# A change to a kernel

A Trainium2 kernel in raw Bass for eight cores. Each change is traced through the code before it is run; then its result is given, and at the end why.

## The inputs

From the reference program:

~~~python
D_MODEL = 1024
BATCH = 8
SEQ = 2048
DEPTH = 1
GRID_W = 64
CTX_LEN = 256
CONV_W = 512
CONV_K = 3
N_HEADS = 8
N_KV_HEADS = 2
HEAD_DIM = 64
ATT_W = N_HEADS * HEAD_DIM
KV_W = N_KV_HEADS * HEAD_DIM
WINDOW = 128
BLOCK = 128
ROPE_BASE = 10000.0
N_GROUPS = 4
EXPERTS_PER_GROUP = 8
N_EXPERTS = N_GROUPS * EXPERTS_PER_GROUP
TOP_K = 2
EXPERT_FF = 256
N_MOD = 6
NORM_EPS = 1e-6
NEG_INF = -1e30
IN_SIZES = (CONV_W, CONV_W, CONV_W, ATT_W, KV_W, KV_W, D_MODEL, D_MODEL)
IN_COLS = sum(IN_SIZES)
KV_OFF = 3 * CONV_W + ATT_W
kernel_name = 'hybrid_shortconv_swa_hmoe_dit_block'
def setup_inputs(seed: int = 0) -> dict:
    key = jax.random.key(seed)
    ks = jax.random.split(key, 24)
    f32 = jnp.float32
    D = D_MODEL
    def nrm(k, shape, scale):
        return jax.random.normal(k, shape, f32) * scale
    return {
        'x': nrm(ks[0], (BATCH, SEQ, D), 1.0),
        'c': nrm(ks[1], (BATCH, D), 1.0),
        'ctx': nrm(ks[2], (BATCH, CTX_LEN, D), 1.0),
        'c_ctx': nrm(ks[3], (D,), 1.0),
        'w_ada': nrm(ks[4], (DEPTH, D, N_MOD * D), 0.5 * D ** -0.5),
        'b_ada': nrm(ks[5], (DEPTH, N_MOD * D), 0.02),
        'norm1_g': 1.0 + nrm(ks[6], (DEPTH, D), 0.01),
        'w_in': nrm(ks[7], (DEPTH, D, IN_COLS), D ** -0.5),
        'w_conv': nrm(ks[8], (DEPTH, CONV_K, CONV_W), CONV_K ** -0.5),
        'b_conv': nrm(ks[9], (DEPTH, CONV_W), 0.02),
        'w_a': nrm(ks[10], (DEPTH, CONV_W, D), CONV_W ** -0.5),
        'w_b': nrm(ks[11], (DEPTH, ATT_W, D), ATT_W ** -0.5),
        'sink': nrm(ks[12], (DEPTH, N_HEADS), 0.5),
        'w_o': nrm(ks[13], (DEPTH, D, D), D ** -0.5),
        'norm2_g': 1.0 + nrm(ks[14], (DEPTH, D), 0.01),
        'w_group': nrm(ks[15], (DEPTH, D, N_GROUPS), D ** -0.5),
        'b_group': nrm(ks[16], (DEPTH, N_GROUPS), 0.01),
        'w_router': nrm(ks[17], (DEPTH, D, N_EXPERTS), D ** -0.5),
        'b_router': nrm(ks[18], (DEPTH, N_EXPERTS), 0.01),
        'w_up': nrm(ks[19], (DEPTH, N_EXPERTS, D, 2 * EXPERT_FF), D ** -0.5),
        'w_down': nrm(ks[20], (DEPTH, N_EXPERTS, EXPERT_FF, D), EXPERT_FF ** -0.5),
        'final_g': 1.0 + nrm(ks[21], (D,), 0.01),
    }
~~~

## The kernel

This version passes the check below. Parts that the changes do not touch are left out, as marked.

~~~python
import heapq
from contextlib import ExitStack
import numpy as np
import concourse.bass as bass
import concourse.bacc as bacc
import concourse.mybir as mybir
from concourse.bass_utils import run_bass_kernel_spmd
F32 = mybir.dt.float32
BF16 = mybir.dt.bfloat16
I32 = mybir.dt.int32
ALU = mybir.AluOpType
AF = mybir.ActivationFunctionType
AX = mybir.AxisListType
L = 2048
CTX = 256
D = 1024
NE = 32
BIG = 1.0e30
CAP = 256
NDYN = 15
NBLK = NE + NDYN
NRING = 6
OOBV = 1 << 20
NRC = 352
SBW = 53200
WINDOW = 300
class Sched:
    ENGS = ("pe", "act", "dve", "pool", "sp")
    def __init__(self, nc, stack):
        self.nc = nc
        self.stack = stack
        self.ops = []
        self.esem = {e: stack.enter_context(nc.semaphore("sem_" + e)) for e in self.ENGS}
        self.dsems = {}
        self.lw = np.full(SBW, -1, dtype=np.int64)
        self.lr = {e: np.full(SBW, -1, dtype=np.int64) for e in self.ENGS}
        self.dreads = []
        self.res = {}
        self.cache = {}
    def _dsem(self, key):
        if key not in self.dsems:
            self.dsems[key] = self.stack.enter_context(self.nc.semaphore("dsem_%d" % len(self.dsems)))
        return self.dsems[key]
    def _where(self, a):
# ... lines 45 to 61 left out
        return None, got
    def _cost(self, eng, outs, dma, cost, fast):
        if dma is not None:
            return (0.9 if eng == "pool" else 0.1), (cost or 0.0)
# ... lines 66 to 77 left out
        return 0.12 + n / 900.0, 0.0
    def op(self, eng, fn, reads=(), writes=(), dma=None, cost=None, fast=False):
        oid = len(self.ops)
        deps = set()
        rd, wr = [], []
        for a in reads:
            k, c = self._where(a)
            if k is not None and k[0] == "psum":
                wr.append((k, c))
            else:
                rd.append((k, c))
        for a in writes:
            wr.append(self._where(a))
        for k, c in rd:
            if k is None:
                deps.update(np.unique(self.lw[c]).tolist())
            else:
                st = self.res.get(k)
                if st is not None and st[0] is not None:
                    deps.add(st[0])
        for k, c in wr:
            if k is None:
                deps.update(np.unique(self.lw[c]).tolist())
                for e in self.ENGS:
                    deps.update(np.unique(self.lr[e][c]).tolist())
                lo, hi = c[0], c[-1]
                for o, oc in self.dreads:
                    if oc[0] <= hi and oc[-1] >= lo and o not in deps and np.isin(oc, c, assume_unique=True).any():
                        deps.add(o)
            else:
                st = self.res.get(k)
                if st is not None:
                    if st[0] is not None:
                        deps.add(st[0])
                    deps.update(st[1])
        deps.discard(-1)
        self.ops.append(dict(eng=eng, fn=fn, deps=deps, dma=dma, sig=False, cost=self._cost(eng, writes, dma, cost, fast)))
        for k, c in rd:
            if k is None:
                if dma is not None:
                    self.dreads.append((oid, c))
                else:
                    self.lr[eng][c] = oid
            else:
                self.res.setdefault(k, [None, []])[1].append(oid)
        for k, c in wr:
            if k is None:
                self.lw[c] = oid
            else:
                self.res[k] = [oid, []]
        return oid
# ... lines 129 to 146 left out
        def finish(i, end):
            o = ops[i]
            o["end"] = end
            for s_ in succ[i]:
                same = ops[s_]["eng"] == o["eng"] and o["dma"] is None
                at[s_] = max(at[s_], end + (0.02 if same else lat))
                left[s_] -= 1
                if left[s_] == 0:
                    heapq.heappush(ev, (at[s_], 0, s_))
        def rates(t):
            act_ = [r for r in rings if rings[r][0] and rings[r][0][0][2] <= t + 1e-9]
            if len(act_) == 2:
                return {r: rings[r][1] for r in act_}
            return {r: 1.0 for r in act_}
# ... lines 161 to 179 left out
        def next_dma(t):
            best = None
            rt = rates(t)
            for r in rings:
                q = rings[r][0]
                if q:
                    c = t + q[0][1] / rt[r] if r in rt else q[0][2]
                    best = c if best is None else min(best, c)
            return best
# ... lines 189 to 279 left out
        def semof(k):
            return self.esem[k[1]] if k[0] == "e" else self._dsem(k[1])
# ... lines 282 to 291 left out
                def body(eng, lst=lst, fin=fin):
                    for waits, o in lst:
                        for k, v in waits:
                            eng.wait_ge(semof(k), v)
                        ins = o["fn"](eng)
                        if o["tick"] is not None:
                            k, v = o["tick"]
                            ins.then_inc(semof(k), 16 if k[0] == "d" else 1)
                    for k, v in fin:
                        eng.wait_ge(semof(k), v)
                getattr(block, handles[e])(body)
def weave(main, side):
    tm = float(sum(c for c, _ in main)) or 1.0
    ts = float(sum(c for c, _ in side)) or 1.0
    done_m, done_s, j = 0.0, 0.0, 0
    for c, f in main:
        while j < len(side) and done_s / ts <= done_m / tm:
            side[j][1]()
            done_s += side[j][0]
            j += 1
        f()
        done_m += c
    while j < len(side):
        side[j][1]()
        j += 1
def build_program():
    nc = bacc.Bacc("TRN2", target_bir_lowering=False)
    def DIN(n, s):
        return nc.dram_tensor(n, list(s), F32, kind="ExternalInput").ap()
# ... lines 321 to 331 left out
    hd_d = nc.dram_tensor("hd", [L, D], BF16).ap()
    yd_d = nc.dram_tensor("yd", [2 * L, D], BF16).ap()
    out_d = nc.dram_tensor("out", [L, D], F32, kind="ExternalOutput").ap()
    with ExitStack() as st:
        sb = st.enter_context(nc.sbuf_tensor("sb", [128, SBW], F32))
        ps = [st.enter_context(nc.psum_tensor("ps%d" % i, [128, 512], F32)) for i in range(8)]
        S = Sched(nc, st)
        def view(off, n, dt=F32):
            assert off % 4 == 0
            if dt == BF16:
                return sb[:, off // 4:(off + 2 * n) // 4].bitcast(BF16)
            v = sb[:, off // 4:off // 4 + n]
            return v if dt == F32 else v.bitcast(dt)
        top = [0]
        def alloc(nbytes):
            o = top[0]
            top[0] += nbytes
            assert top[0] <= SBW * 4, top[0]
            return o
        def const(n, dt=F32):
            es = 2 if dt == BF16 else 4
            return view(alloc(n * es), n, dt)
# ... lines 354 to 359 left out
        toki = [const(2 * n_, I32).rearrange("p (s n) -> p s n", n=n_) for n_ in (NE, NDYN)]
        eidi = const(2 * NDYN, I32); dsm = const(16); rb = const(432, BF16)
        HT0 = alloc(36864)
        HT = [view(HT0 + c * 8192, 4096, BF16).rearrange("p (k n) -> p k n", n=512) for c in range(4)]
        HT.append(view(HT0 + 32768, 2048, BF16).rearrange("p (k n) -> p k n", n=256))
        QO0 = alloc(16384)
        QO = [view(QO0 + c * 4096, 2048, BF16).rearrange("p (j n) -> p j n", n=512) for c in range(4)]
        UC0 = alloc(16400)
        UC = view(UC0, 8200, BF16).rearrange("p (j n) -> p j n", n=2050)
# ... lines 369 to 397 left out
        def slot(i, n=512):
            return view(wbytes[i], 4096, BF16).rearrange("p (k n) -> p k n", n=n)
        def slotf(i):
            return view(wbytes[i], 4096, BF16)
# ... lines 402 to 415 left out
        HX = HT0 + 32768
# ... lines 417 to 420 left out
        def x1t(t):
            c, i = divmod(t, 4)
            if i < 2:
                return view(HT0 + c * 8192 + i * 4096, 1024).rearrange("p (a n) -> p a n", n=256)
            if i == 2:
                return view(QO0 + c * 4096, 1024).rearrange("p (a n) -> p a n", n=256)
            return UCf[:, :, c * 256:(c + 1) * 256]
        def q4(a):
            return a.rearrange("p (a n) -> p a n", n=256)
        def nbytes(a):
            n = 4
            for _, k_ in [tuple(d) for d in a.ap]:
                n *= k_
            return n
        def gdma(out, in_, key, reads=(), also=()):
            S.op("pool", lambda e: e.dma_start(out=out, in_=in_), reads=reads, writes=[out] + list(also), dma=key, cost=nbytes(out) / 340e3)
        def sdma(out, in_, key, reads=(), also=()):
            S.op("sp", lambda e: e.dma_start(out=out, in_=in_), reads=reads, writes=[out] + list(also), dma=key, cost=nbytes(out) / 300e3)
        def mm(out, lst, reads):
            def fn(e):
                ins = None
                for (o, l, r, s0, s1) in lst:
                    ins = e.matmul(o, lhsT=l, rhs=r, start=s0, stop=s1)
                return ins
            us = 0.0
            for (o, l, r, s0, s1) in lst:
                n = 1
                for _, k_ in [tuple(d) for d in o.ap][1:]:
                    n *= k_
                us += max(n, 128) * (4 if r.dtype == F32 else 1) / 2350.0
            S.op("pe", fn, reads=reads, writes=[out], cost=us)
        def act(out, in_, func, scale=1.0, extra=(), accum=None):
            w = [out] + ([accum] if accum is not None else [])
            if accum is None:
                S.op("act", lambda e: e.activation(out=out, in_=in_, func=func, scale=scale), reads=[in_] + list(extra), writes=w)
            else:
                S.op("act", lambda e: e.activation(out=out, in_=in_, func=func, accum_out=accum), reads=[in_], writes=w)
        def tt(out, a, b, op, eng="dve"):
            S.op(eng, lambda e: e.tensor_tensor(out=out, in0=a, in1=b, op=op), reads=[a, b], writes=[out])
        def ttb(out, a, b, op, rd):
            S.op("dve", lambda e: e.tensor_tensor(out=out, in0=a, in1=b, op=op), reads=rd, writes=[out])
        def ts(out, a, s1, s2, o0, o1=None, rd=(), eng="dve"):
            if o1 is None:
                S.op(eng, lambda e: e.tensor_scalar(out=out, in0=a, scalar1=s1, scalar2=None, op0=o0), reads=[a] + list(rd), writes=[out])
            else:
                S.op(eng, lambda e: e.tensor_scalar(out=out, in0=a, scalar1=s1, scalar2=s2, op0=o0, op1=o1), reads=[a] + list(rd), writes=[out])
        def stt(out, a, s, b, o0, o1, rd=(), eng="dve"):
            S.op(eng, lambda e: e.scalar_tensor_tensor(out=out, in0=a, scalar=s, in1=b, op0=o0, op1=o1), reads=[a, b] + list(rd), writes=[out])
        def cpy(out, a, eng="dve"):
            S.op(eng, lambda e: e.tensor_copy(out=out, in_=a), reads=[a], writes=[out], fast=a.dtype == BF16)
        def recip(out, a):
            S.op("dve", lambda e: e.reciprocal(out=out, in_=a), reads=[a], writes=[out])
        pools = {}
        def setpool(name, banks):
            pools[name] = [list(banks), 0]
        def bank(name):
            p = pools[name]
            b = p[0][p[1] % len(p[0])]
            p[1] += 1
            return ps[b]
# ... lines 481 to 485 left out
        def x_load(t):
            src = x_d[t * 128:(t + 1) * 128, :] if t < 16 else ctx_d[(t - 16) * 128:(t - 15) * 128, :]
            sdma(xs[t % 6], src, ("xs", t % 6), also=[("xl", t)])
# ... lines 489 to 502 left out
        def late_loads():
            gdma(C2, c2_d, "c_c2", [("xl", 5)]); gdma(S2, s2_d, "c_s2", [("xl", 5)])
        def late_loads2():
            gdma(slotf(6), wsl_d[2], ("w", 6), [("xl", 13)])
        def late_loads3():
            gdma(slotf(7), wsl_d[3], ("w", 7), [("xl", 17)])
            gdma(m01, m01_d, "c_m01", [("xl", 17)])
            gdma(wrt.rearrange("p k n -> p (k n)"), wrt_d, "c_wrt", [("xl", 17)])
            gdma(rb, rb_d, "c_rb", [("xl", 17)])
# ... lines 512 to 536 left out
        def n1_sq(t):
            act(junk, xs[t % 6], AF.Square, accum=ss[:, t:t + 1])
        def rs_a(rs, s_):
            ts(rs, s_, 1.0 / D, 1e-6, ALU.mult, ALU.add)
            act(rs, rs, AF.Sqrt)
# ... lines 542 to 551 left out
            def fn(e):
                ins = None
                for k in range(8):
                    ins = e.transpose(psb[:, k * 128:(k + 1) * 128], x2[:, k * 128:(k + 1) * 128], identb)
                return ins
            S.op("pe", fn, reads=[x2, identb], writes=[b_[:]], cost=0.6)
            return b_
        def n1_copy(t, b_):
            src = b_[:, :].bitcast(BF16).rearrange("p (k n) -> p k n", n=128)
            cc_, tc = (t // 4, t % 4) if t < 16 else (4, t - 16)
            dst = HT[cc_][:, :, tc * 128:(tc + 1) * 128]
            if t % 2 == 0:
                act(dst, src, AF.Copy)
            else:
                cpy(dst, src)
        def n1_step(t):
            def f():
                n1_sq(t)
                rs_a(rstd[:, t:t + 1], ss[:, t:t + 1])
                recip(rstd[:, t:t + 1], rstd[:, t:t + 1])
                n1_copy(t, n1_apply(t))
            return f
        def cx_step(c, j):
            def f():
                w_ = cxw[j // 2]; jj = j % 2
                bA = bank("main"); bB = bank("main")
                mm(bA[:], [(bA[:], w_[:, k, 2 * jj * 128:(2 * jj + 1) * 128], HT[c][:, k, :], k == 0, k == 7) for k in range(8)],
                   [w_[:, :, 2 * jj * 128:(2 * jj + 1) * 128], HT[c]])
                mm(bB[:], [(bB[:], w_[:, k, (2 * jj + 1) * 128:(2 * jj + 2) * 128], HT[c][:, k, :], k == 0, k == 7) for k in range(8)],
                   [w_[:, :, (2 * jj + 1) * 128:(2 * jj + 2) * 128], HT[c]])
                act(tmpA[j % 2], bA[:], AF.Copy)
                tt(UC[:, j, 1 + c * 512:1 + (c + 1) * 512], bB[:], tmpA[j % 2], ALU.mult)
            return f
        _ru = [0]
        def proj_step(w_, c, dst):
            def f():
                i = _ru[0] % 2
                _ru[0] += 1
                bA = bank("main")
                mm(bA[:], [(bA[:], w_[:, k, :], HT[c][:, k, :], k == 0, k == 7) for k in range(8)], [w_, HT[c]])
                act(qr[i], bA[:], AF.Copy)
                bB = bank("main")
                mm(bB[:], [(bB[:], pmb, qr[i], True, True)], [pmb, qr[i]])
                cs = slice(c * 512, (c + 1) * 512)
                tt(tmpA[i], bA[:], C2[:, cs], ALU.mult)
                tt(tmpB[i], bB[:], S2[:, cs], ALU.mult)
                tt(dst, tmpA[i], tmpB[i], ALU.add)
            return f
        def v_step(tiles):
            def f():
                bV = bank("main")
                lst = []
                for i, t in enumerate(tiles):
                    h_ = HT[t // 4]; o = (t % 4) * 128
                    for k in range(8):
                        lst.append((bV[:, i * 128:(i + 1) * 128], h_[:, k, o:o + 128], kvw[:, k, 128:256], k == 0, k == 7))
                mm(bV[:], lst, [HT[tiles[0] // 4], kvw[:, :, 128:256]])
                n = len(tiles)
                src = bV[:, 0:n * 128].rearrange("p (t v d) -> p t v d", v=2, d=64)
                dst = Vx[:, tiles[0]:tiles[0] + n, :].rearrange("p t (v d) -> p t v d", d=65)[:, :, :, 0:64]
                act(dst, src, AF.Copy)
            return f
        for t in range(4):
            n1_step(t)()
        late_loads()
        for pc in (0, 2049):
            v_ = UC[:, :, pc:pc + 1]
            S.op("dve", lambda e, v_=v_: e.memset(v_, 0.0), writes=[v_])
        for c in range(4):
            main = [(3.4, cx_step(c, j)) for j in range(4)]
# ... lines 622 to 629 left out
        mm(bK[:], [(bK[:, 0:256], kvw[:, k, 0:128], HT[4][:, k, :], k == 0, k == 7) for k in range(8)], [kvw[:, :, 0:128], HT[4]])
        act(kT[:, 2048:2304], bK[:, 0:256], AF.Copy)
        v_step([16, 17])()
        wsb = [wsx[0], wsx[1], view(P0 + 2048, 4096, BF16)]
        def mod2_load(n):
            i = n % 2 if n < 6 else 2
            gdma(wsb[i], wad_d[4 + n], ("wsx", i))
        act(esb, esb, AF.Exp)
        gdma(slotf(0), wab_d[0], ("w", 0), [("xl", 17)]); gdma(slotf(1), wab_d[1], ("w", 1), [("xl", 17)])
        gdma(slotf(2), wsl_d[4], ("w", 2), [("xl", 17)]); gdma(slotf(3), wsl_d[6], ("w", 3), [("xl", 17)])
        gdma(slotf(4), wsl_d[5], ("w", 4), [("xl", 17)]); gdma(slotf(5), wsl_d[7], ("w", 5), [("xl", 17)])
        def mod2_step(n):
            def f():
                mod2_load(n)
                w2 = wsb[n % 2 if n < 6 else 2]
                w_ = w2.rearrange("p (k n) -> p k n", n=512)
                b_ = bank("misc")
                lst = []
                for j in range(4):
                    for k in range(8):
                        lst.append((b_[:, j:j + 1], w_[:, k, j * 128:(j + 1) * 128], scb1[:, k:k + 1], k == 0, k == 7))
                mm(b_[:], lst, [w2, scb1])
                tt(mod2T[:, n * 4:(n + 1) * 4], b_[:, 0:4], b2T[:, n * 4:(n + 1) * 4], ALU.add)
            return f
        def expand(vecT, dst, scale=1.0):
            for h in range(2):
                b_ = bank("misc")
                mm(b_[:], [(b_[:, j * 128:(j + 1) * 128], vecT[:, h * 4 + j:h * 4 + j + 1].to_broadcast([128, 128]), identf, True, True)
                           for j in range(4)], [vecT, identf])
                act(dst[:, h * 512:(h + 1) * 512], b_[:], AF.Copy, scale=scale)
        def mod2_finish():
            stt(a2T, mod2T[:, 16:24], 1.0, ng2T, ALU.add, ALU.mult)
            expand(mod2T[:, 0:8], G1, scale=0.5)
        def n2_vectors():
            expand(a2T, A2b)
            expand(mod2T[:, 8:16], B2b)
# ... lines 666 to 672 left out
            def f():
                i = _cv[0] % 2
                _cv[0] += 1
                t_ = cvt[i]
                o0 = c * 512
                ts(t_, UC[:, j, o0:o0 + 512], wcs[:, j * 3:j * 3 + 1], bcs[:, j:j + 1], ALU.mult, ALU.add, rd=[wcs, bcs])
                stt(t_, UC[:, j, o0 + 1:o0 + 513], wcs[:, j * 3 + 1:j * 3 + 2], t_, ALU.mult, ALU.add, rd=[wcs])
                stt(t_, UC[:, j, o0 + 2:o0 + 514], wcs[:, j * 3 + 2:j * 3 + 3], t_, ALU.mult, ALU.add, rd=[wcs])
                b_ = bank("main")
                mm(b_[:], [(b_[:], bw[:, k, j * 128:(j + 1) * 128], HT[c][:, k, :], k == 0, k == 7) for k in range(8)],
                   [bw[:, :, j * 128:(j + 1) * 128], HT[c]])
                tt(UC[:, j, o0:o0 + 512], b_[:], t_, ALU.mult)
# ... lines 685 to 700 left out
        def sc_step(u, i):
            def f():
# ... lines 703 to 708 left out
                p_ = Pbs[u["pb"]][:, i, :]
                act(p_, b_[:], AF.Exp, scale=0.125)
                if mk is not None:
                    p4 = p_.rearrange("p (b n) -> p b n", n=128)
                    m_ = m01[:, mk * 128:(mk + 1) * 128]
                    S.op("pool", lambda e: e.tensor_tensor(out=p4, in0=p4, in1=m_.unsqueeze(1).to_broadcast([128, 4, 128]), op=ALU.mult),
                         reads=[p_, m_], writes=[p_])
            return f
        def pv_step(u):
            def f():
# ... lines 719 to 732 left out
                ot = otm[u["n"] % 2].rearrange("p (j v d) -> p j v d", v=2, d=64)[:, :, kvh, :]
                S.op("dve", lambda e: e.tensor_tensor(out=ot, in0=O4[:, :, 0:64], in1=d_[:, 4:8].unsqueeze(2).to_broadcast([128, 4, 64]), op=ALU.mult),
                     reads=[b_[:], d_[:, 4:8]], writes=[ot])
            return f
        def tr_step(n):
            def f():
                ot = otm[n % 2]
                b_ = bank("misc")
                psb = b_[:, :].bitcast(BF16)
                S.op("pe", lambda e: [e.transpose(psb[:, j * 128:(j + 1) * 128], ot[:, j * 128:(j + 1) * 128], identb) for j in range(4)][-1],
                     reads=[ot, identb], writes=[b_[:]], cost=0.3)
                act(QO[n // 4][:, :, (n % 4) * 128:(n % 4 + 1) * 128], psb[:, 0:512].rearrange("p (j n) -> p j n", n=128), AF.Copy)
            return f
        def att_steps(cs):
            out = []
            for u in [u for c in cs for u in att_units(c)]:
                out += [(0.62, sc_step(u, k)) for k in range(len(u["kts"]))]
                out.append((0.3, pv_step(u)))
                if u["kvh"] == 1:
                    out.append((0.3, tr_step(u["n"])))
            return out
# ... lines 754 to 762 left out
        def fold_step(q):
            def f():
                h, k2 = divmod(q, 4)
                s_ = wst[q % 2]
                sdma(s_, wo_d[h, :, k2 * 1024:(k2 + 1) * 1024], ("wst", q % 2))
                g_ = G1[:, h * 512:(h + 1) * 512]
                ttb(wov[h][:, 2 * k2:2 * k2 + 2, :], s_.rearrange("p (k n) -> p k n", n=512), g_.unsqueeze(1).to_broadcast([128, 2, 512]), ALU.mult, [s_, g_])
            return f
# ... lines 771 to 773 left out
        def gate_step(c, oc):
            def f():
                os_ = slice(oc * 128, (oc + 1) * 128); gs = slice((oc % 4) * 128, (oc % 4 + 1) * 128)
                tv = []
                for (g_, w_, src) in ((ga[oc // 4], wav, UC[:, :, c * 512:(c + 1) * 512]), (gb[oc // 4], wbv, QO[c])):
# ... lines 779 to 782 left out
                    _ta[0] += 1
                    act(t_, bG[:], AF.Tanh, scale=0.5)
                    stt(t_, t_, 1.0, bY[:], ALU.add, ALU.mult)
                    tv.append(t_)
                tt(mT[c % 2][:, oc, :], tv[0], tv[1], ALU.add)
            return f
        def x1_load(c):
            for t in range(4 * c, 4 * c + 4):
                sdma(x1t(t), x_d[t * 128:(t + 1) * 128, :].rearrange("p (a n) -> p a n", n=256), ("x1", t), also=[("x1", t)])
        def wo_step(t):
            def f():
                c, i = divmod(t, 4)
                for h in range(2):
                    b_ = bank("main")
                    m_ = mT[c % 2][:, :, i * 128:(i + 1) * 128]
                    mm(b_[:], [(b_[:], m_[:, k, :], wov[h][:, k, :], k == 0, k == 7) for k in range(8)], [m_, wov[h]])
                    xv = x1t(t)[:, 2 * h:2 * h + 2, :]
                    tt(xv, xv, q4(b_[:]), ALU.add)
                act(q4(junkw), x1t(t), AF.Square, accum=ss2[:, t:t + 1])
            return f
        def rstd2_step(t0, n):
            def f():
                r_ = rstd2[:, t0:t0 + n]
                rs_a(r_, ss2[:, t0:t0 + n])
                recip(r_, r_)
            return f
        def xhb(t):
            return xh[t % 4] if t >= 12 else xh[t % 2]
        def n2_apply(t):
            def f():
                xb = xhb(t)
                stt(q4(t1f), x1t(t), rstd2[:, t:t + 1], q4(A2b), ALU.mult, ALU.mult, rd=[rstd2[:, t:t + 1]])
                tt(xb, t1f, B2b, ALU.add)
                S.op("sp", lambda e: e.dma_start(out=hd_d[t * 128:(t + 1) * 128, :], in_=xb), reads=[xb], writes=[("hd", t)], dma=("hd", t % 4), cost=0.9)
            return f
        def n2_tr(t):
            def f():
                b_ = bank("misc")
                psb = b_[:, :].bitcast(BF16)
                x2 = xhb(t)
                def fn(e):
                    ins = None
                    for k in range(8):
                        ins = e.transpose(psb[:, k * 128:(k + 1) * 128], x2[:, k * 128:(k + 1) * 128], identb)
                    return ins
                S.op("pe", fn, reads=[x2, identb], writes=[b_[:]], cost=0.6)
                act(hTt[t % 2], psb.rearrange("p (k n) -> p k n", n=128), AF.Copy)
            return f
        def n2_route(t):
            def f():
                b_ = bank("misc")
                mm(b_[:], [(b_[:, 0:36], hTt[t % 2][:, k, :], wrt[:, k, :], k == 0, k == 7) for k in range(8)], [hTt[t % 2], wrt])
                tt(lg[:, t, :], b_[:, 0:36], brtb, ALU.add)
            return f
        def n2_steps(c):
            ts_ = list(range(4 * c, 4 * c + 4))
            out = [(0.5, rstd2_step(4 * c, 4))]
            for i in range(6):
                if i < 4:
                    out.append((2.0, n2_apply(ts_[i])))
                if 1 <= i <= 4:
                    out.append((1.0, n2_tr(ts_[i - 1])))
                if i >= 2:
                    out.append((0.5, n2_route(ts_[i - 2])))
            return out
# ... lines 848 to 854 left out
        NI = len(items)
# ... lines 856 to 858 left out
        wuv = [r[:, 0:4096].rearrange("p (k n) -> p k n", n=512) for r in ring]
        wdv = [r[:, 4096:6144].rearrange("p (f n) -> p f n", n=1024) for r in ring]
        def W(i, after=()):
            kind, n = items[i]
            r_ = ring[i % NRING]
            if kind == "s":
                gdma(r_, wex_d[n], ("wr", i % NRING), after)
            else:
                def fn(e):
                    v = e.value_load(eidi[0:1, n:n + 1], min_val=0, max_val=NE - 1)
                    c = e.value_load(eidi[0:1, NDYN + n:NDYN + n + 1], min_val=0, max_val=1)
                    return e.dma_start(out=r_, in_=wex_d[bass.ds(v, 1)].rearrange("a p n -> (a p) n"), cond=c > 0)
                S.op("pool", fn, reads=[eidi], writes=[r_], dma=("wr", i % NRING), cost=0.05)
        i32r = rc[:, 0:32]; thr7 = rc[:, 32:39]; acst = rc[:, 39:41]; tcst = rc[:, 41:57]
        one32 = rc[:, 89:121]; i15 = rc[:, 121:136]
# ... lines 874 to 876 left out
        r_M = view(R0 + 2048, 512, BF16).rearrange("p (t n) -> p t n", n=32)
        gsh = view(R0 + 3072, 64).rearrange("p (t n) -> p t n", n=4)
        sm = view(R0 + 3328, 160).rearrange("p (a t) -> p a t", t=16)
        rk = view(R0 + 3968, 32).rearrange("p (k t) -> p k t", t=16)
# ... lines 881 to 884 left out
        _oh = [0]
        def red(out, a, op, cost=0.6):
            S.op("dve", lambda e: e.tensor_reduce(out=out, in_=a, axis=AX.X, op=op), reads=[a], writes=[out], cost=cost)
        def argmax_onehot(src, tmp, oh_, m_, x_, nt, ncol):
            bc = lambda a: a.unsqueeze(2).to_broadcast([128, nt, ncol])
            io = i32r[:, 0:ncol].unsqueeze(1).to_broadcast([128, nt, ncol])
            red(m_, src, ALU.max, 0.25)
            ttb(tmp, src, bc(m_), ALU.is_equal, [src, m_])
            S.op("dve", lambda e: e.scalar_tensor_tensor(out=tmp, in0=tmp, scalar=-64.0, in1=io, op0=ALU.mult, op1=ALU.add), reads=[tmp, i32r], writes=[tmp])
            red(x_, tmp, ALU.min, 0.25)
            ttb(oh_, tmp, bc(x_), ALU.is_equal, [tmp, x_])
        def route_steps(c):
            tl = slice(4 * c, 4 * c + 4)
            smc = lambda a: sm[:, a, tl]
            def pick():
                lgg = lg[:, tl, 0:4]; lge = lg[:, tl, 4:36]
                ml = tm32[0]; tmp = tm32[1]
                argmax_onehot(lgg, gtm[:, 0], gtm[:, 1], smc(0), smc(1), 4, 4)
                ttb(gsh[:, tl, :], lgg, smc(0).unsqueeze(2).to_broadcast([128, 4, 4]), ALU.subtract, [lgg, smc(0)])
                ts(gtm[:, 1], gtm[:, 1], BIG, -BIG, ALU.mult, ALU.add)
                ttb(ml.rearrange("p t (g n) -> p t g n", n=8), lge.rearrange("p t (g n) -> p t g n", n=8),
                    gtm[:, 1].unsqueeze(3).to_broadcast([128, 4, 4, 8]), ALU.add, [lge, gtm[:, 1]])
                argmax_onehot(ml, tmp, Kh[0][:, tl, :], smc(2), smc(3), 4, 32)
                stt(ml, Kh[0][:, tl, :], -BIG, ml, ALU.mult, ALU.add)
                argmax_onehot(ml, tmp, Kh[1][:, tl, :], smc(4), smc(5), 4, 32)
                tt(r_M[:, tl, :], Kh[0][:, tl, :], Kh[1][:, tl, :], ALU.add)
            def rank():
                bR = bank("main")
                o4 = bR[:, 0:128].rearrange("p (t n) -> p t n", n=32)
                lst = [(o4, ustr, r_M[:, tl, :], True, False)]
                for t in range(4 * c):
                    lst.append((o4, ones1, r_M[:, t:t + 1, :].to_broadcast([128, 4, 32]), False, False))
                for t in range(3):
                    lst.append((o4[:, t + 1:4, :], ones1, r_M[:, 4 * c + t:4 * c + t + 1, :].to_broadcast([128, 3 - t, 32]), False, t == 2))
                mm(bR[:], lst, [rb, ones1, r_M[:, 0:4 * c + 4, :]])
                for k in range(2):
                    tmp = tm32[1 + k]
                    ttb(tmp, o4, Kh[k][:, tl, :], ALU.mult, [bR[:], Kh[k][:, tl, :]])
                    red(rk[:, k, tl], tmp, ALU.add, 0.25)
                    ob = OBs[c % 2]
                    ts(ob[:, :, k, 0:32], Kh[k][:, tl, :], acst[:, k:k + 1], None, ALU.mult, rd=[acst])
                    ttb(ob[:, :, k, 32:64], Kh[k][:, tl, :], tcst[:, tl].unsqueeze(2).to_broadcast([128, 4, 32]), ALU.mult, [Kh[k][:, tl, :], tcst])
            def table():
                for t in range(4):
                    for k in range(2):
                        o_ = oh[_oh[0] % 6]
                        _oh[0] += 1
                        ob = OBs[c % 2][:, t, k, :]
                        r_ = rk[:, k, 4 * c + t:4 * c + t + 1]
                        S.op("dve", lambda e, o_=o_, r_=r_: e.tensor_scalar(out=o_, in0=i256, scalar1=r_, scalar2=None, op0=ALU.is_equal),
                             reads=[rb, r_], writes=[o_], cost=0.22)
                        first = c == 0 and t == 0 and k == 0
                        last = c == 3 and t == 3 and k == 1
                        mm(tbank[:], [(tbank[0:64, 0:256], ob, o_, first, last)], [o_, ob])
            return [(4.0, pick), (2.0, rank), (2.5, table)]
        gs_ = lambda c: [(5.1, gate_step(c, oc)) for oc in range(8)]
        weave(gs_(0), att_steps((2,)))
        x1_load(0)
        weave(gs_(1), att_steps((3,)) + [(1.0, fold_step(q)) for q in range(8)])
        x1_load(1)
        setpool("main", range(5))
        tbank = ps[5]
        for t in range(0, 4):
            wo_step(t)()
        weave(gs_(2), [(2.5, mod2_step(6)), (2.5, mod2_step(7))] + n2_steps(0) + [(3.4, wo_step(t)) for t in range(4, 8)] + route_steps(0) + n2_steps(1))
        x1_load(2)
        for t in range(8, 12):
            wo_step(t)()
        weave(gs_(3), n2_steps(2) + route_steps(1) + route_steps(2))
        x1_load(3)
        for i in range(4):
            W(i, [("x1", 15)])
        for t in range(12, 17):
            if t < 16:
                wo_step(t)()
                rstd2_step(t, 1)()
                n2_apply(t)()
            if t > 12:
                n2_tr(t - 1)()
                n2_route(t - 1)()
        for s_ in route_steps(3):
            s_[1]()
        W(4, [("hd", 15)]); W(5, [("hd", 15)])
        XG0 = CS0
        OB0 = CS0 + 16384
        YL0 = M0 + 8192
        X0 = Z1 + 10880
        def slot_rows(tbk, n, ro, to, o):
            tb = view(o, 256)[0:2 * n, :]
            ab = view(o + 1024, 128).rearrange("p (s n) -> p s n", n=64)
            e0 = view(o + 1536, 2 * n).rearrange("p (s n) -> p s n", n=n)
            cpy(tb, tbk[0:2 * n, 0:256])
            S.op("pe", lambda e: [e.transpose(tbk[:, 256 + s_ * 64:256 + s_ * 64 + 2 * n], tb[:, s_ * 128:(s_ + 1) * 128], identf[0:2 * n, 0:2 * n]) for s_ in range(2)][-1],
                 reads=[tb, identf], writes=[tbk[:]], cost=0.5)
            ab2 = ab[:, :, 0:2 * n]
            cpy(ab2, tbk[:, 256:384].rearrange("p (s n) -> p s n", n=64)[:, :, 0:2 * n])
            a1 = ab[:, :, 0:n]; a2 = ab[:, :, n:2 * n]
            ts(e0, a2, 0.0, float(OOBV), ALU.is_equal, ALU.mult)
            stt(a1, a2, 256.0, a1, ALU.mult, ALU.add)
            stt(ro, a1, -256.0, e0, ALU.add, ALU.add)
            ts(to, ro, 1, None, ALU.logical_shift_right)
        slot_rows(tbank, NE, rowi[0], toki[0], X0)
        G2b = view(X0 + 11264, 1024, BF16)
        bG2 = ps[7]
        for h in range(2):
            mm(bG2[:], [(bG2[:, j * 128:(j + 1) * 128], mod2T[:, 24 + h * 4 + j:25 + h * 4 + j].to_broadcast([128, 128]), identf, True, True) for j in range(4)],
               [mod2T, identf])
            act(G2b[:, h * 512:(h + 1) * 512], bG2[:], AF.Copy)
        def gates():
            act(gsh, gsh, AF.Exp)
            g_ = sm[:, 6, :]; d_ = sm[:, 7, :]; s_ = sm[:, 8, :]
            red(g_, gsh, ALU.add, 0.25)
            recip(g_, g_)
            tt(d_, sm[:, 4, :], sm[:, 2, :], ALU.subtract)
            act(d_, d_, AF.Exp)
            ts(s_, d_, 1.0, None, ALU.add)
            recip(s_, s_)
            tt(g12[:, 0, :], s_, g_, ALU.mult)
            tt(g12[:, 1, :], g12[:, 0, :], d_, ALU.mult)
            gf = g12.rearrange("p k t -> p (k t)")
            gbf = view(OV0, 32, BF16); gr = view(OV0 + 64, 32)
            cpy(gbf, gf); cpy(gp[:, 0, :], gbf)
            tt(gr, gf, gp[:, 0, :], ALU.subtract)
            cpy(gbf, gr); cpy(gp[:, 1, :], gbf)
            tt(gp[:, 2, :], gr, gp[:, 1, :], ALU.subtract)
        OV0 = OB0 + 8192
        gates()
        ovt = view(OV0, 96).rearrange("p (a n) -> p a n", n=32)
        rki = view(OV0 + 384, 96, I32).rearrange("p (a n) -> p a n", n=32)
        rkf = view(OV0 + 768, 64).rearrange("p (a n) -> p a n", n=32)
        blk = view(OV0 + 1024, 32)
        eidf = view(OV0 + 1152, NDYN)
        big = view(OV0 + 1280, 512)
        ov7 = big[:, 0:224].rearrange("p (e j) -> p e j", j=7)
        cm15 = big[:, 0:480].rearrange("p (j e) -> p j e", e=32)
        b3 = big.rearrange("p (t n) -> p t n", n=32)
        OB15 = view(Z1 + 4224, 480, BF16).rearrange("p (i n) -> p i n", n=NDYN)
        OBV15 = view(Z1 + 5184, 960, BF16).rearrange("p (i n) -> p i n", n=2 * NDYN)
        bO = ps[7]
        def over_a():
            mm(bO[:], [(bO[:, 0:32], ones1, r_M[:, t, :], t == 0, t == 15) for t in range(16)], [ones1, r_M])
            ttb(ov7, bO[:, 0:32].unsqueeze(2).to_broadcast([128, 32, 7]), thr7.unsqueeze(1).to_broadcast([128, 32, 7]), ALU.is_gt, [bO[:], thr7])
            red(ovt[:, 0, :], ov7, ALU.add)
            S.op("dve", lambda e: e.tensor_tensor_scan(out=ovt[:, 1, :], data0=one32, data1=ovt[:, 0, :], initial=0.0, op0=ALU.mult, op1=ALU.add),
                 reads=[one32, ovt[:, 0, :]], writes=[ovt[:, 1, :]])
            tt(ovt[:, 2, :], ovt[:, 1, :], ovt[:, 0, :], ALU.subtract)
            ttb(cm15, ovt[:, 1, :].unsqueeze(1).to_broadcast([128, NDYN, 32]), i15.unsqueeze(2).to_broadcast([128, NDYN, 32]), ALU.is_le, [ovt[:, 1, :], i15])
            red(eidf, cm15, ALU.add)
            ts(eidi[0:1, 0:NDYN], eidf[0:1, :], float(NE - 1), None, ALU.min)
            ts(eidi[0:1, NDYN:2 * NDYN], eidf[0:1, :], float(NE) - 0.5, None, ALU.is_lt)
        def over_b():
            rf = rk.rearrange("p k t -> p (k t)")
            cpy(rki[:, 0, :], rf)
            ts(rki[:, 1, :], rki[:, 0, :], 8, None, ALU.logical_shift_right)
            ts(rki[:, 2, :], rki[:, 0, :], 255, None, ALU.bitwise_and)
            cpy(rkf, rki[:, 1:3, :])
            for k in range(2):
                ttb(b3, Kh[k], ovt[:, 2, :].unsqueeze(1).to_broadcast([128, 16, 32]), ALU.mult, [Kh[k], ovt[:, 2, :]])
                red(blk[:, k * 16:(k + 1) * 16], b3, ALU.add)
            tt(blk, blk, rkf[:, 0, :], ALU.add)
            stt(blk, rkf[:, 0, :], 0.5, blk, ALU.is_gt, ALU.mult)
            ts(blk, blk, -1.0, None, ALU.add)
            ttb(OB15, i15.unsqueeze(1).to_broadcast([128, 32, NDYN]), blk.unsqueeze(2).to_broadcast([128, 32, NDYN]), ALU.is_equal, [i15, blk])
            for k in range(2):
                ks = slice(k * 16, (k + 1) * 16)
                ts(OBV15[:, ks, 0:NDYN], OB15[:, ks, :], acst[:, k:k + 1], None, ALU.mult, rd=[acst])
                ttb(OBV15[:, ks, NDYN:2 * NDYN], OB15[:, ks, :], tcst.unsqueeze(2).to_broadcast([128, 16, NDYN]), ALU.mult, [OB15[:, ks, :], tcst])
        def over_c(q):
            def f():
                for i in range(8 * q, 8 * q + 8):
                    o_ = oh[_oh[0] % 6]
                    _oh[0] += 1
                    r_ = rkf[:, 1, i:i + 1]
                    S.op("dve", lambda e, o_=o_, r_=r_: e.tensor_scalar(out=o_, in0=i256, scalar1=r_, scalar2=None, op0=ALU.is_equal),
                         reads=[rb, r_], writes=[o_], cost=0.22)
                    mm(bO[:], [(bO[0:2 * NDYN, 0:256], OBV15[:, i, :], o_, i == 0, i == 31)], [o_, OBV15[:, i, :]])
            return f
        over_at = {0: [over_a], 1: [over_b]}
        for q in range(4):
            over_at[2 + q // 2] = over_at.get(2 + q // 2, []) + [over_c(q)]
        over_at[3].append(lambda: slot_rows(bO, NDYN, rowi[1], toki[1], OV0 + 1280))
        XG = [view(XG0 + i * 2048, 1024, BF16) for i in range(8)]
        xg_all = view(XG0, 8192, BF16)
        S.op("pool", lambda e: e.memset(xg_all, 0.0), writes=[xg_all])
        YB = [view(OB0 + i * 2048, 1024, BF16) for i in range(4)] + [view(YL0 + i * 2048, 1024, BF16) for i in range(4)]
        FGt = view(Z1 + 4096, 1024)
        XT = [view(X0 + i * 4096, 2048, BF16).rearrange("p (k n) -> p k n", n=256) for i in range(2)]
        acT = [view(X0 + 8192 + i * 1024, 512, BF16).rearrange("p (f n) -> p f n", n=256) for i in range(2)]
        sab = [view(X0 + 10240 + i * 512, 256, BF16) for i in range(2)]
        junk2 = [view(Z1 + i * 2048, 1024, BF16) for i in range(2)]
        hdk = [("hd", t) for t in range(16)]
        def G(i):
            for s in range(2):
                x_ = XG[(i % 4) * 2 + s]
                kd, n = items[i]
                ix = toki[0 if kd == "s" else 1][:, s, n:n + 1]
                S.op("pool", lambda e, x_=x_, ix=ix: e.indirect_dma_start(
                    out=x_, out_offset=None, in_=hd_d, in_offset=bass.IndirectOffsetOnAxis(ap=ix, axis=0), bounds_check=L - 1, oob_is_err=False),
                    reads=hdk + [ix], writes=[x_], dma=("XG", i % 4, s), cost=0.8 if items[i][0] == "s" else 0.05)
        def T(i):
            for s in range(2):
                x_ = XG[(i % 4) * 2 + s]
                psb = ps[s][:, :].bitcast(BF16)
                def fn(e, x_=x_, psb=psb):
                    ins = None
                    for k in range(8):
                        ins = e.transpose(psb[:, k * 128:(k + 1) * 128], x_[:, k * 128:(k + 1) * 128], identb)
                    return ins
                S.op("pe", fn, reads=[x_, identb], writes=[ps[s][:]], cost=0.5)
                cpy(XT[i % 2][:, :, s * 128:(s + 1) * 128], psb.rearrange("p (k n) -> p k n", n=128))
        def U(i):
            r = i % NRING
            for j in range(2):
                b = ps[2 + j]
                lst = []
                for a_ in range(2):
                    for k in range(8):
                        lst.append((b[:, a_ * 256:(a_ + 1) * 256], wuv[r][:, k, a_ * 256 + j * 128:a_ * 256 + (j + 1) * 128], XT[i % 2][:, k, :], k == 0, k == 7))
                mm(b[:], lst, [wuv[r], XT[i % 2]])
                act(sab[j], b[:, 0:256], AF.Silu)
                tt(acT[i % 2][:, j, :], b[:, 256:512], sab[j], ALU.mult)
        def F(i):
            r = i % NRING
            S.op("dve", lambda e: e.tensor_tensor(out=wdv[r], in0=wdv[r], in1=G2b.unsqueeze(1).to_broadcast([128, 2, 1024]), op=ALU.mult),
                 reads=[wdv[r], G2b], writes=[wdv[r]], cost=1.2)
        def Dn(i):
            r = i % NRING
            for s in range(2):
                yb = YB[(i % 4) * 2 + s]
                for h in range(2):
                    b = ps[4 + (i * 4 + s * 2 + h) % 3]
                    a_ = acT[i % 2][:, :, s * 128:(s + 1) * 128]
                    w_ = wdv[r][:, :, h * 512:(h + 1) * 512]
                    mm(b[:], [(b[:], a_[:, f, :], w_[:, f, :], f == 0, f == 1) for f in range(2)], [a_, w_])
                    act(yb[:, h * 512:(h + 1) * 512], b[:], AF.Copy)
        def O(i):
            for s in range(2):
                q = (i % 4) * 2 + s
                kd, n = items[i]
                ix = rowi[0 if kd == "s" else 1][:, s, n:n + 1]
                S.op("pool", lambda e, q=q, ix=ix: e.indirect_dma_start(
                    out=yd_d, out_offset=bass.IndirectOffsetOnAxis(ap=ix, axis=0),
                    in_=YB[q], in_offset=None, bounds_check=2 * L - 1, oob_is_err=False),
                    reads=[YB[q], ix], writes=[("yd", i, s)], dma=("YB", q), cost=0.8 if items[i][0] == "s" else 0.05)
        for i in range(4):
            G(i)
        T(0)
        for i in range(NI + 1):
            if i < NI:
                U(i)
            if i + 1 < NI:
                T(i + 1)
            if i < NI:
                F(i)
            for f_ in over_at.get(i, []):
                f_()
            if i >= 1:
                Dn(i - 1)
                O(i - 1)
            if i == 0:
                G(4)
            if i == 12:
                sdma(FGt, fg_d.partition_broadcast(128), 'c_fg')
            if i + 5 < NI:
                G(i + 5)
            if i >= 1 and i - 1 + NRING < NI:
                W(i - 1 + NRING)
        NYT = 8
        YT = [view(W1 + i * 4096, 2048, BF16).rearrange("p (k n) -> p k n", n=1024) for i in range(NYT)]
        ydk = [("yd", i, s) for i in range(NI) for s in range(2)]
        def yload(t):
            y_ = YT[t % NYT]
            S.op("sp", lambda e: e.dma_start(out=y_, in_=yd_d[t * 256:(t + 1) * 256, :].rearrange("(p k) n -> p k n", k=2)),
                 reads=ydk, writes=[y_], dma=("YT", t % NYT), cost=1.7)
        for t in range(NYT):
            yload(t)
        dgs = [view(o, 768, BF16).rearrange("p (k a n) -> p k a n", k=2, n=128) for o in (OV0, OV0 + 1536, HX, HX + 1536)]
        setpool("main", range(8))
        def diag_step(t):
            for k_ in range(2):
                for a_ in range(3):
                    g_ = gp[:, a_, k_ * 16 + t:k_ * 16 + t + 1]
                    act(dgs[t % 4][:, k_, a_, :], identb, AF.Copy, scale=g_, extra=[g_])
        def sum_step(t):
            dg = dgs[t % 4]; y_ = YT[t % NYT]
            for h in range(2):
                b_ = bank("main")
                mm(b_[:], [(b_[:], dg[:, k_, a_, :], y_[:, k_, h * 512:(h + 1) * 512], k_ + a_ == 0, k_ + a_ == 3) for k_ in range(2) for a_ in range(3)], [dg, y_])
                xv = x1t(t)[:, 2 * h:2 * h + 2, :]
                tt(xv, xv, q4(b_[:]), ALU.add)
            if t + NYT < 16:
                yload(t + NYT)
            act(q4(junk2[t % 2]), x1t(t), AF.Square, accum=ss3[:, t:t + 1])
        def out_step(t0, t1):
            r_ = rstd3[:, t0:t1]
            rs_a(r_, ss3[:, t0:t1])
            recip(r_, r_)
            for u in range(t0, t1):
                xu = x1t(u)
                stt(xu, xu, rstd3[:, u:u + 1], q4(FGt), ALU.mult, ALU.mult, rd=[rstd3[:, u:u + 1]])
                S.op("sp", lambda e, u=u, xu=xu: e.dma_start(out=out_d[u * 128:(u + 1) * 128, :].rearrange("p (a n) -> p a n", n=256), in_=xu),
                     reads=[xu], writes=[("out", u)], dma=("out", u % 4), cost=1.7)
        for t in range(4):
            diag_step(t)
# ... lines 1189 to 1200 left out
def _host_consts():
# ... lines 1202 to 1205 left out
    col = (tok % 64).astype(np.float32)
    ang = np.concatenate([row[:, None] * inv_freq[None, :], col[:, None] * inv_freq[None, :]], axis=1).astype(np.float32)
    cos = np.cos(ang).astype(np.float32); sin = np.sin(ang).astype(np.float32)
    p = np.arange(128)
# ... lines 1210 to 1215 left out
    m_next = (j <= i).astype(np.float32)
    m01 = np.concatenate([m_prev, m_next], axis=1)
    m_ = np.arange(128)
    swm = (m_ // 64) * 64 + ((m_ % 64) + 32) % 64
# ... lines 1220 to 1222 left out
def _kslot(w, nk):
    n = w.shape[1]
    return np.ascontiguousarray(w.reshape(nk, 128, n).transpose(1, 0, 2).reshape(128, nk * n))
def _in_slots(w):
    b0, cg0, xin0, q0, k0, ga0, gb0 = 0, 512, 1024, 1536, 2048, 2304, 3328
    r = lambda o, n: list(range(o, o + n))
    cx = []
    for j in range(4):
        cx += r(cg0 + j * 128, 128) + r(xin0 + j * 128, 128)
    q = []
    for j in range(4):
        q += r(q0 + j * 64, 64) + r(q0 + (4 + j) * 64, 64)
    sets = [cx[:512], cx[512:], q, r(b0, 512), r(ga0, 512), r(ga0 + 512, 512), r(gb0, 512), r(gb0 + 512, 512)]
    return np.stack([_kslot(w[:, s], 8) for s in sets]), _kslot(w[:, r(k0, 256)], 8)
def _expert_rows(wu, wd):
    a = wu.reshape(NE, 8, 128, 512).transpose(0, 2, 1, 3).reshape(NE, 128, 4096)
    b = wd.reshape(NE, 2, 128, D).transpose(0, 2, 1, 3).reshape(NE, 128, 2048)
    return np.ascontiguousarray(np.concatenate([a, b], axis=2))
def _route_consts():
    rc = np.zeros((128, NRC), dtype=np.float32)
# ... lines 1243 to 1256 left out
_NC_CACHE = {}
def kernel(x, c, ctx, c_ctx, w_ada, b_ada, norm1_g, w_in, w_conv, b_conv, w_a, w_b, sink, w_o,
# ... lines 1259 to 1268 left out
    w_b0 = f(w_b)[0]
    wb_rows = np.concatenate([w_b0[o:o + 64] for j in range(4) for o in (j * 64, (4 + j) * 64)], axis=0)
    w_o0 = f(w_o)[0]
    rc, rb = _route_consts()
    shared = dict(
# ... lines 1274 to 1282 left out
        sinkp=f(sink)[0],
        wrt=_kslot(np.concatenate([f(w_group)[0], f(w_router)[0]], axis=1), 8),
        brt=np.ascontiguousarray(np.concatenate([f(b_group)[0], f(b_router)[0]], axis=0)),
        wex=_expert_rows(f(w_up)[0], f(w_down)[0]), rc=rc, rb=rb,
        c2=c2, s2=s2, ident=ident, m01=m01, pm=pm,
# ... lines 1288 to 1290 left out
    for b in range(8):
        m = dict(shared)
        m["x"] = x[b]
        m["ctx"] = ctx[b]
        m["cc"] = np.ascontiguousarray(np.concatenate([c[b].reshape(8, 128).T, cct], axis=1))
        in_maps.append(m)
    res = run_bass_kernel_spmd(nc, in_maps, core_ids=list(range(8)))
    return np.stack([np.asarray(res.results[b]["out"], dtype=np.float32) for b in range(8)], axis=0)
~~~

## The check

Each version is built for the chip and then run in the instruction-level simulator with its race detector on. The run must end, and the outputs must be finite and agree with the reference within bounds. A version can fail by a data race, a semaphore race, a deadlock, NaN or inf, wrong values, a read of memory that it has not written, or a refusal by the build. The simulator fills memory that was never written with NaN and refuses most reads of bytes that still belong to an earlier tile.

## Change 1, to the kernel above

~~~diff
--- before.py
+++ after.py
@@ -953,7 +953,7 @@
         weave(gs_(3), n2_steps(2) + route_steps(1) + route_steps(2))
         x1_load(3)
         for i in range(4):
-            W(i, [("x1", 15)])
+            W(i, [("x1", 12), ("x1", 13), ("x1", 14), ("x1", 15)])
         for t in range(12, 17):
             if t < 16:
                 wo_step(t)()
@@ -964,7 +964,7 @@
                 n2_route(t - 1)()
         for s_ in route_steps(3):
             s_[1]()
-        W(4, [("hd", 15)]); W(5, [("hd", 15)])
+        W(4, [("hd", 15)])
         XG0 = CS0
         OB0 = CS0 + 16384
         YL0 = M0 + 8192
@@ -1064,8 +1064,6 @@
             over_at[2 + q // 2] = over_at.get(2 + q // 2, []) + [over_c(q)]
         over_at[3].append(lambda: slot_rows(bO, NDYN, rowi[1], toki[1], OV0 + 1280))
         XG = [view(XG0 + i * 2048, 1024, BF16) for i in range(8)]
-        xg_all = view(XG0, 8192, BF16)
-        S.op("pool", lambda e: e.memset(xg_all, 0.0), writes=[xg_all])
         YB = [view(OB0 + i * 2048, 1024, BF16) for i in range(4)] + [view(YL0 + i * 2048, 1024, BF16) for i in range(4)]
         FGt = view(Z1 + 4096, 1024)
         XT = [view(X0 + i * 4096, 2048, BF16).rearrange("p (k n) -> p k n", n=256) for i in range(2)]
@@ -1126,8 +1124,11 @@
                     out=yd_d, out_offset=bass.IndirectOffsetOnAxis(ap=ix, axis=0),
                     in_=YB[q], in_offset=None, bounds_check=2 * L - 1, oob_is_err=False),
                     reads=[YB[q], ix], writes=[("yd", i, s)], dma=("YB", q), cost=0.8 if items[i][0] == "s" else 0.05)
-        for i in range(4):
-            G(i)
+        G(0)
+        G(1)
+        W(5, [toki[0]])
+        G(2)
+        G(3)
         T(0)
         for i in range(NI + 1):
             if i < NI:
~~~

### Trace

1. The diff, hunk by hunk.
 - Hunk 1: `W(0)` to `W(3)` now name four resources, `("x1", 12)` to `("x1", 15)`. The target rings 0 to 3 are the same.
 - Hunk 2: `W(5, [("hd", 15)])` is dropped here and `W(4, ...)` stays.
 - Hunk 3: `xg_all = view(XG0, 8192, BF16)` and its pool memset to 0.0 are removed. That is 16384 bytes per partition from `XG0 = CS0`, covering all eight `XG` views of 2048 bytes.
 - Hunk 4: the loop over `G(0..3)` becomes `G(0)`, `G(1)`, `W(5, [toki[0]])`, `G(2)`, `G(3)`. This touches ring 5, key `("wr", 5)`, and reads `toki[0]`.

2. Hunk 1. `W` passes `after` to `gdma` as `reads`. The names are written by `x1_load(3)`, where `sdma(..., also=[("x1", t)])` runs for t = 12 to 15 just before. `op` does `deps.add(st[0])` for each, so each load gains up to three more dependencies on earlier SP DMAs. They all have lower op ids, so no cycle can form. Each of them uses its own key `("x1", t)`, so its semaphore belongs to that transfer. This hunk only adds order, and it closes.

3. Hunks 2 and 4, ring 5. Does anything read ring slot 5 between the old place and the new one? The readers are `wuv[r]` in `U(i)` and `wdv[r]` in `F(i)` and `Dn(i)`, with `r = i % NRING`. First trips: `U(0)` uses 0 and `U(1)` uses 1. `U(5)` is the first with r = 5, and it is emitted after `G(3)`. A middle trip: at i = 6, `W(5-1+6)` = `W(10)` is never called; the index is i-1+6, so i = 6 calls `W(11)` with slot 5, after `Dn(5)`. Hence `W(5)` still precedes `U(5)`, and `W(11)` still follows `Dn(5)`. The last refill is `W(NI-1)`, as before. The order of uses of key `("wr", 5)` is unchanged: `W(5)`, `W(11)`, and so on.

4. Does ring 5 still wait for the old tenants of its bytes once `("hd", 15)` is gone? `gdma` gives `writes=[out]`, and `op` collects `self.lw[c]`, every `self.lr[e][c]` and overlapping `self.dreads`. If an `xh` buffer feeding the `hd` store shared these bytes, that store sits in `dreads` and would be found. The removed name was therefore not the only hazard edge. This closes at the `dreads` loop.

5. `toki[0]` as a read name. It is an SBUF view of int32, last written by `slot_rows(tbank, NE, rowi[0], toki[0], X0)`, whose final line is `ts(to, ro, 1, None, ALU.logical_shift_right)`. That write comes before `G(0)`. The read is bookkeeping: the DMA does not touch those bytes. It puts a wait on the DVE result, and `dreads` gains one entry. `toki[0]` is not written again, and `slot_rows(bO, ...)` writes `toki[1]`. No cycle arises.

6. A cast DMA on the pool queue: the Trainium skill, page "DMA: Bandwidth & Descriptors", puts casts on GpSimd only. `W(5)` is still issued from pool, so it stays legal.

7. Hunk 3, ordering first. The memset was a pool write that waited for old users of the region, and each `G` then waited for the memset. Without it, is `G(0)` unordered against them? `G` has `writes=[x_]`, so it takes `lw`, `lr` and `dreads` over its own 2048 bytes directly. No data race follows. Across views, `XG[(i % 4) * 2 + s]` gives G(0) views 0 and 1, G(3) views 6 and 7, and G(4) views 0 and 1 again after `T(0)` has read them.

8. Hunk 3, contents. Does every gather fill all 128 rows of its view? The index is `toki`, which is `rowi` shifted right by one. For an empty slot `a2 = 0`, so `e0 = 1048576`; `a1 = 0` gives `ro = -256 + 1048576 = 1048320`, and `to = 524160`. The gather has `bounds_check=L - 1` = 2047 and `oob_is_err=False`, so that row is skipped and its bytes in `x_` stay as they were.

9. How many such rows are there? There are 2048 tokens times TOP_K = 2, or 4096 picks, over 32 experts: 128 on average, against `CAP = 256` slots in two halves. For an average expert s = 0 is about full and s = 1 about empty. On the first four items, the four s = 1 views (`XG[1]`, `[3]`, `[5]`, `[7]`) therefore keep mostly stale rows. Later items reuse those views and again leave most of their rows untouched, so the stale bytes persist.

10. Does anything read the skipped rows? `T(i)` transposes all of `x_` with `e.transpose(psb[...], x_[...], identb)`, 128 rows at a time, and copies all 256 columns into `XT`. `U(i)` streams all 256 columns, `act(sab[j], b[:, 0:256], AF.Silu)` evaluates all of them, and `Dn` writes all rows of `YB`. Only `O(i)` skips them: its index is 1048320, above `2 * L - 1` = 4095. In exact arithmetic each slot stays in its own column and row, so finite garbage would never reach `yd`.

11. Is the garbage finite as bf16? The region starts at `CS0`. Its allocation is left out, so its last tenants cannot be listed. The phases before it hold many fp32 tenants: `wst` loaded from fp32 `wo_d`, `G1`, `A2b`, `tmpA`. Any fp32 word read as two bf16 values gives a low half of arbitrary mantissa bits, where about 1 in 256 has an all-ones exponent, which is NaN or inf. One stale row of 1024 bf16 over fp32 bytes has 512 such halves, so about two bad values. Bytes never written would be NaN outright. Only a region wholly holding finite bf16 values of ordinary size would be clean.

12. What would one such value do? It enters the transpose against `identb`. If that is evaluated as a product, NaN times 0 is NaN and the whole output column range for that feature is spoiled, live tokens included. If it is a pure move, the NaN still goes through the copy, the matmul and Silu and into `YB`, which is NaN on the way. The Trainium skill says that the transpose writes the input dtype uncast, and does not say how NaN behaves in it. Very large finite halves can also overflow in `U`. The zero fill was the only line giving these rows a value.

13. Weighing. Hunks 1, 2 and 4 only shift or add dependencies, and the tracker covers them. Removing the zero fill leaves about half the slot rows with stale bytes that are then read as bf16 on every schedule. Whether they are non-finite rests on the omitted layout at `CS0`, but fp32 leftovers are likely there. The forecast is NaN or inf met at the first `T`/`U` on an s = 1 view, with a pass remaining possible if the old tenants were bf16.

Verdict before the run: it produces NaN or inf (chance of passing: 36 in 100).

### Result

The version produced NaN or inf.

~~~text
NonfiniteError: ps1 has 240 nan elements, 0.18310546875%
~~~

## Trying a fix

Steps 8 to 11 found this fault. The message's `ps1` is the bank that `T` fills from an s = 1 view; 240 of its 128 x 1024 bf16 elements are 0.18310546875%. Every slot row needs finite bytes before its gather, s = 0 rows of underfilled experts included.

~~~diff
--- before.py
+++ after.py
@@ -1065,4 +1065,6 @@
         over_at[3].append(lambda: slot_rows(bO, NDYN, rowi[1], toki[1], OV0 + 1280))
         XG = [view(XG0 + i * 2048, 1024, BF16) for i in range(8)]
+        xg_all = view(XG0, 8192, BF16)
+        S.op("pool", lambda e: e.memset(xg_all, 0.0), writes=[xg_all])
         YB = [view(OB0 + i * 2048, 1024, BF16) for i in range(4)] + [view(YL0 + i * 2048, 1024, BF16) for i in range(4)]
         FGt = view(Z1 + 4096, 1024)
~~~

The fill covers all eight views, 16384 bytes per partition, and `G` waits for it through `lw`, so skipped rows hold zeros at first use and finite earlier tokens later. No space is added. The moved `W(5)`, its `toki[0]` dependency and the four `x1` names stay. The remaining risk is a fault in that new order that the NaN hid, but the tracker derives ring 5's hazards from its bytes, so a pass is very likely. Chance of passing: 95 in 100.

The patched version passed the check.

The run confirms that the restored fill cures the fault: rows that a gather skips now start as zeros. It gives up hunk 3 altogether, including the freedom of `G(0)` from a Pool fill. The four `x1` names and the moved `W(5)` stay and passed together; neither was tested alone, and the patched version was not run on a chip.

## Why change 1 failed

The deciding rule, from the code and the check's message, is that a row skipped under `bounds_check=L - 1, oob_is_err=False` must hold finite bf16 values when `T` reads it. Bytes that an earlier tenant wrote in another dtype do not ensure that. The `xg_all` memset supplied it before the change.

A chip would read the same kind of stale bytes. If its transpose only moves values, a NaN stays in its own slot, which `O` skips; if it multiplies by `identb`, live slots suffer. Chip harm is not settled.

The trace in hindsight. Steps 8 to 11 decided it: the skipped rows, the full-width transpose and stale bytes, likely fp32 leftovers, read as bf16. Step 3 is false in "`W(10)` is never called": `i - 1 + NRING` is 10 at i = 5, so `W(10)` is called there; `W(11)` at i = 6 is right.

Step 11 rested on left-out layout when it offered `wst`, `G1`, `A2b`, `tmpA` as examples of fp32 tenants. Its rate of 1 in 256 low halves gives 256 over a view whose 128 rows are all stale, close to the 240 seen, but does not name the tenant. Step 12's doubt is settled for the simulator: an `identb` product would spread each NaN over 128 outputs, and 240 is not a multiple of 128, so values were moved. The chip stays open. Step 13's doubt about clean bf16 tenants is settled against it.

To carry over. When a change removes a fill ahead of an indirect gather that skips out-of-range rows, check whether a later instruction reads the whole tile, and which bytes, in which dtype, the skipped rows then hold.
